# A change to a kernel

A Trainium2 kernel in raw Bass. Each change is traced through the code before it is run; then its result is given, and at the end why.

## The inputs

From the reference program:

~~~python
D_MODEL = 1024
BATCH = 1
SEQ = 256
DEPTH = 2
CHUNK = 64
HEAD_DIM = 64
ROT_DIM = HEAD_DIM // 4
ROPE_THETA = 500000.0
N_HEADS_A = 6
N_HEADS_B = 5
N_HEADS_C = 5
WIDTH_A = N_HEADS_A * HEAD_DIM
WIDTH_B = N_HEADS_B * HEAD_DIM
WIDTH_C = N_HEADS_C * HEAD_DIM
MIX_WIDTH = WIDTH_A + WIDTH_B + WIDTH_C
IDX_HEADS = 8
IDX_DIM = 64
TOPK_MAX = 256
PREV_CHUNKS = 8
BAND = (PREV_CHUNKS + 1) * CHUNK
REL_CLIP = 128
Q_BLOCK = 128
N_BRANCH = 3
FFN_HIDDEN = -(-8 * D_MODEL // (3 * 256)) * 256
RMS_EPS = 1e-6
FORGET_BIAS_LO = 2.0
FORGET_BIAS_HI = 6.0
SPLIT_SIZES = (WIDTH_A, WIDTH_A, WIDTH_A, IDX_HEADS * IDX_DIM, IDX_DIM, IDX_HEADS,
               3 * WIDTH_B, 3 * WIDTH_C, N_HEADS_C, N_BRANCH * D_MODEL)
IN_WIDTH = sum(SPLIT_SIZES)
N_MIXERS = 2
MOBA_HEADS = 16
MOBA_BLOCK = 256
MOBA_TOPK = 3
MOBA_Q_CHUNK = 32
DIL_GROUPS = ((128, 1), (512, 4), (2048, 16))
DIL_HEADS_PER_GROUP = 4
DIL_HEADS = DIL_HEADS_PER_GROUP * len(DIL_GROUPS)
DIL_BLOCK = 128
def setup_inputs(seed=0):
    out = dict(first_inputs(seed))
    for name, value in second_inputs(seed + 1).items():
        if name != "x":
            out[name + "_2"] = value
    return out
def setup_inputs(seed=0):
    import zlib
    import numpy as np
    out = dict(_drawn_inputs(seed))
    spreads = {}
    factors = {'ada_b': 3.32, 'norm1_g': 3.155}
    for name, (base, spread) in spreads.items():
        noise = np.random.default_rng([zlib.crc32(name.encode()), seed]).standard_normal(out[name].shape)
        drawn = base * np.exp(spread * noise) if base else spread * noise
        out[name] = __import__('jax').numpy.asarray(drawn.astype(out[name].dtype))
    for name, factor in factors.items():
        out[name] = (out[name] * factor).astype(out[name].dtype)
    return out
~~~

## The kernel

This version passes the check below. Parts that the changes do not touch are left out, as marked.

~~~python
from contextlib import ExitStack
import numpy as np
import concourse.bass as bass
from concourse import mybir
F32 = mybir.dt.float32
F32R = mybir.dt.float32r
I32 = mybir.dt.int32
ALU = mybir.AluOpType
ACT = mybir.ActivationFunctionType
AX_X = mybir.AxisListType.X
P = 128
S = 256
NT = S // P
D = 1024
KT = D // P
CW = 512
DEPTH = 2
DH = 64
CHUNK = 64
HA, HB, HC, HI = 6, 5, 5, 8
FFN = 2816
DFF = 4096
# ... lines 23 to 27 left out
RMS_EPS, LN_EPS = 1e-6, 1e-5
# ... lines 29 to 40 left out
FC = QC + 3 * HC * DH
GATE = FC + HC
# ... lines 43 to 47 left out
NH = 4
NV = 5
UNIT_K = 2
def constants():
# ... lines 52 to 54 left out
    parts = [("ident", np.eye(P)), ("ones", np.ones((P, P)))]
# ... lines 56 to 61 left out
    parts.append(("inv", np.tile(inv.astype(np.float32)[None], (P, 1))))
# ... lines 63 to 67 left out
    parts.append(("eps", np.tile(np.array([[RMS_EPS, LN_EPS]]), (P, 1))))
    for g, (window, dil) in enumerate(DIL):
        parts.append((f"dil{g}", np.where((d >= 0) & (d <= window) & (d % dil == 0), 0.0, NEG)))
    at, cols = {}, 0
    for name, a in parts:
        at[name] = (cols, cols + a.shape[1])
# ... lines 74 to 77 left out
        self.sem, self.name, self.known, self.new = sem, name, book[0], book[1]
# ... lines 79 to 83 left out
    def at(self, event):
        return self.known[self.name, event] if self.known else 1
def plan():
    chunks, stream = [], []
    count = {"w": 0, "ada": 0, "vec": 0}
    pair = [0]
    def chunk(key, src, row0, ktiles, col0, ncols, steps=None):
        c = dict(key=key, kind="gemm", pair=pair[0] % 2, ncols=ncols, units=[])
        pair[0] += 1
        for k0 in range(0, ktiles, UNIT_K):
            n = min(UNIT_K, ktiles - k0)
            u = dict(kind="w", index=count["w"], n=n, ncols=ncols, src=(src, row0 + k0 * P, n, col0, ncols))
            u["tiles"] = [[(k0 + i, i)] for i in range(n)] if steps is None else steps[k0 // UNIT_K]
            count["w"] += 1
            c["units"].append(u)
        chunks.append(c)
        return c
    def vec(name, src, col0, ncols=CW):
        v = dict(kind="vec", index=count["vec"], name=name, src=(src, col0, ncols), ncols=ncols)
        count["vec"] += 1
        return v
    def ada(l, c):
        units = []
# ... lines 107 to 175 stand in the diff
    out += [dict(kind="B", h=h, q=QB + h * DH, k=KB + h * DH, v=VB + h * DH, o=(HA + h) * DH) for h in range(HB)]
    out += [dict(kind="C", h=h, q=QC + h * DH, k=KC + h * DH, v=VC + h * DH, o=(HA + HB + h) * DH) for h in range(HC)]
    out += [dict(kind="A", h=h, q=QA + h * DH, k=KA + h * DH, v=VA + h * DH, o=h * DH) for h in range(HA)]
    return out
def heads_two(i):
    n = (MOBA_H, DIL_H)[i]
    kind = "MD"[i]
    return [dict(kind=kind, h=h, q=h * DH, k=(n + h) * DH, v=(2 * n + h) * DH, o=h * DH) for h in range(n)]
# ... lines 184 to 186 left out
def program(nc, ctx, dram, out, cat, book):
    chunks, stream = plan()
    by_key = {c["key"]: c for c in chunks}
    vec_of = {i["name"]: i for i in stream if i["kind"] == "vec"}
    ring = [i for i in stream if i["kind"] != "vec"]
    for n, i in enumerate(ring):
# ... lines 193 to 196 left out
    def place(name, shape, dt=F32, at=None):
# ... lines 198 to 204 left out
    X, _ = place("x_rows", [P, NT, D])
    O, _ = place("o_rows", [P, NT, D])
    HT, _ = place("turned", [P, KT + 1, 2, S], F32R)
    RAW, _ = place("raw_units", [P, NR, UNIT_K, CW])
    HI_, _ = place("hi_units", [P, NH, UNIT_K, CW], F32R)
    LO, _ = place("lo_units", [P, NH, UNIT_K, CW], F32R)
    VEC, _ = place("row_vectors", [P, NV, CW])
    PROJ, union = place("proj_rows", [P, NT, PROJ_W])
    GATES, _ = place("gate_rows", [P, NT, 3 * D])
    MOD, _ = place("mod_rows", [P, 6 * D])
    AT, _ = place("turned_wide", [P, DFF // P, 2, S], F32R, at=union)
    TG, _ = place("ffn_tanh", [P, 2, NT, CW], at=union + FFN // P * 2 * S * 4)
    RT, _ = place("mlp_relu", [P, 2, NT, CW], at=union + DFF // P * 2 * S * 4)
    QKV, _ = place("qkv_rows", [P, NT, 3 * D], at=union)
    RTMP, _ = place("rotary_tmp", [P, 2, CW], at=union + DFF // P * 2 * S * 4)
    QKV_END = union + NT * 3 * D * 4
    QKT2, _ = place("qk_turned_2", [DH, 3, 2 * S], at=QKV_END)
    PT2, _ = place("probs_turned_2", [P, 3, 3 * P], at=QKV_END + 3 * 2 * S * 4)
    SM, _ = place("scores", [P, 3, 3 * P])
    PT, _ = place("probs_turned", [P, 2, 3 * P])
    QKT, _ = place("qk_turned", [DH, 2, 2 * S])
    KIT, _ = place("idx_keys_turned", [DH, S])
    IDX, _ = place("idx_scores", [P, 3 * P])
    MB, _ = place("bias_masks", [P, HB, S])
    CM, cm_at = place("forget_masks", [P, HC, 3 * P])
    LB, _ = place("logf_wide", [P, NT, P])
    n_const = cat["eps"][1]
    CON, _ = place("constants", [P, n_const])
    DILM, _ = place("dilated_masks", [P, 3, S], at=cm_at)
    SMALL, _ = place("small", [P, 420])
    SQ = SM[:, :, :].rearrange("p a b -> p (a b)")[:, 0:NT * CW].rearrange("p (t n) -> p t n", t=NT)
    POS, _ = place("positions_int", [P, NT], I32)
    RB, _ = place("rel_rows", [DEPTH * HB, 2 * REL + 1], at=cm_at)
    RE, _ = place("rel_extended", [DEPTH * HB, 3 * P], at=cm_at + 2048)
    assert max(top) <= nc.sbuf_usable_end, (max(top), nc.sbuf_usable_end)
    scratch = nc.dram_tensor("rel_scratch", [DEPTH * HB, 3 * P], F32)
    def con(name):
        a, b = cat[name]
        return CON[:, a:b]
# ... lines 244 to 255 left out
    BANK = [ctx.enter_context(nc.psum_tensor(f"bank{i}", [P, CW], F32)) for i in range(8)]
    SB_ = (4, 5)
# ... lines 258 to 262 left out
    def sem(name):
        return ctx.enter_context(nc.semaphore(name))
# ... lines 265 to 268 left out
    x_in, c_in, pos_in, const_in, rel_in = (sem(n) for n in ("x_in", "c_in", "pos_in", "const_in", "rel_in"))
    scratch_in, dil_in, out_in = sem("scratch_in"), sem("dil_in"), sem("out_in")
# ... lines 271 to 273 left out
    unit_used = signal("unit_used")
# ... lines 275 to 281 left out
    rows = signal("rows")
# ... lines 283 to 301 left out
    def vec_ready(e, name):
        v = vec_of[name]
        e.wait_ge(vec_in[v["index"] % NV], 16 * (v["index"] // NV + 1))
        return VEC[:, v["index"] % NV, 0:v["ncols"]]
    vectors = [i for i in stream if i["kind"] == "vec"]
    def freed_by(vec):
        what, *ix = vec["name"]
        if what in ("ada_b", "b_in", "b_gate"):
            return drained, ({"ada_b": "ada", "b_in": "proj", "b_gate": "gate"}[what], *ix)
# ... lines 311 to 313 left out
    def _(sp):
# ... lines 315 to 317 left out
        for item in stream:
# ... lines 319 to 329 left out
            if old is not None and old["kind"] == "w":
                sp.wait_ge(lo_ready.sem, lo_ready.at(old["index"]))
            elif old is not None:
                sp.wait_ge(ada_used.sem, ada_used.at(old["index"]))
            if item["kind"] == "ada":
                l, c, i = item["l"], item["c"], item["i"]
                ada_seen += 1
                if ada_seen == KT:
                    sp.dma_start(X[:, :, :], dram["x"][0].rearrange("(t p) d -> p t d", p=P)).then_inc(x_in, 16)
                src = dram["ada_w"][l].rearrange("(p k) n -> p k n", p=P)[:, i * UNIT_K:(i + 1) * UNIT_K, c * CW:(c + 1) * CW]
                sp.dma_start(RAW[:, item["slot"], :, :], src).then_inc(raw_in[item["slot"]], 16)
            else:
                src, row0, n, col0, ncols = item["src"]
                a = tile_rows(src)[row0:row0 + n * P, col0:col0 + ncols].rearrange("(k p) n -> p k n", p=P)
                key = item["index"]
                if key == dil_at:
                    sp.wait_ge(masked.sem, masked.at((DEPTH - 1, HI + HB + HC - 1)))
# ... lines 347 to 354 left out
    def _(pool):
        for u in (i for i in ring if i["kind"] == "w"):
            s, n, w = u["index"] % NH, u["n"], u["ncols"]
            pool.wait_ge(hi_ready.sem, hi_ready.at(u["index"]))
            pool.tensor_tensor(LO[:, s, 0:n, 0:w], RAW[:, u["slot"], 0:n, 0:w], HI_[:, s, 0:n, 0:w].bitcast(F32),
                               ALU.subtract).then_inc(lo_ready.sem, lo_ready.mark(u["index"]))
    @block.tensor
    def _(pe):
        todo = [c for c in chunks]
        def pair_free(c):
            if c["before"][0] == "mi":
                pe.wait_ge(act_side.sem, act_side.at(("relu", *c["before"][1:])))
            else:
                pe.wait_ge(drained.sem, drained.at(c["before"]))
        def unit(c, i, A):
            u = c["units"][i]
            if i == 0 and c["before"] is not None:
                pair_free(c)
            pe.wait_ge(lo_ready.sem, lo_ready.at(u["index"]))
            s, w = u["index"] % NH, u["ncols"]
            nt = [(a, b) for tile in u["tiles"] for a, b in tile]
            for t in range(NT):
                for m, (a, b) in enumerate(nt):
                    xs = A[:, a, :, t * P:(t + 1) * P]
                    passes = ((0, HI_), (0, LO), (1, HI_))
                    for q, (part, W) in enumerate(passes):
                        ins = pe.matmul(BANK[2 * c["pair"] + t][:, 0:w], xs[:, part, :], W[:, s, b, 0:w],
                                        start=(i == 0 and m == 0 and q == 0),
                                        stop=(i == len(c["units"]) - 1 and m == len(nt) - 1 and q == 2))
            ins.then_inc(unit_used.sem, unit_used.mark(u["index"]))
        def ada_sum(c):
            _, l, n = c["key"]
# ... lines 387 to 393 stand in the diff
                c = todo.pop(0)
                if c["kind"] == "ada":
                    ada_sum(c)
                else:
                    for i in range(len(c["units"])):
                        unit(c, i, A)
        def turn(tag, src, groups, n, ready, ntiles=KT):
            g = groups[n]
            if n >= 2:
                pe.wait_ge(turned_lo.sem, turned_lo.at((tag, groups[n - 2])))
            signal_, event = ready(g)
            pe.wait_ge(signal_.sem, signal_.at(event))
            for t in range(NT):
                for j in range(min(2, ntiles - 2 * g)):
# ... lines 408 to 417 stand in the diff
                    pe.wait_ge(turned_lo.sem, turned_lo.at((tag, n - 1)))
                    unit(c, n - 1, A)
        def wide(tag, n, name):
            c = todo.pop(0)
            last = n - 1
            width = (FFN - last * CW if name == "ffo" else CW) // P
            for i in range(len(c["units"])):
                if i == 2 * last - 2:
                    turn_ffn(pe, turned, turned_lo, rows, drained, tag, last, width, BANK, TQ, TP, O, con)
                pe.wait_ge(turned_lo.sem, turned_lo.at((tag, i // 2, 1)))
                unit(c, i, AT)
            gemms(AT, until=(name,))
        def attention(tag, heads, src, weave, pipe):
            real = lambda h: 0 <= h < len(heads) and heads[h]["kind"] != "I"
            for k in range(len(heads) + pipe["weigh"]):
                h = k - pipe["score"]
                if 0 <= h < len(heads):
# ... lines 435 to 439 left out
                    bank = BANK[SB_[h % 2]]
# ... lines 441 to 446 left out
                if k < len(heads):
# ... lines 448 to 452 left out
                    for col, at in ((hd["q"], 0), (hd["k"], S))[:2 if with_k else 1]:
                        for t in range(NT):
                            ins = pe.transpose(BANK[pipe["tq"][k % n_tq]][0:DH, at + t * P:at + (t + 1) * P],
                                               src[:, t, col:col + DH], con("ident"))
# ... lines 457 to 459 left out
                if real(h):
                    bank = BANK[pipe["tp"][h % n_tp]]
# ... lines 462 to 464 left out
                    pe.matmul(bank[:, 384:448], pt[:, 0:P], src[:, 0, v:v + DH], start=True, stop=True)
                    pe.matmul(bank[:, 448:512], pt[:, P:2 * P], src[:, 0, v:v + DH], start=True, stop=False)
                    pe.matmul(bank[:, 448:512], pt[:, 2 * P:3 * P], src[:, 1, v:v + DH], start=False, stop=True)\
# ... lines 468 to 470 left out
                if real(h):
                    pe.wait_ge(exped.sem, exped.at((tag, h)))
                    if real(h - n_tp):
                        pe.wait_ge(head_out.sem, head_out.at((tag, h - n_tp)))
                    bank = BANK[pipe["tp"][h % n_tp]]
                    for at, cols in ((0, slice(S, S + P)), (P, slice(0, P)), (2 * P, slice(P, S))):
# ... lines 477 to 485 stand in the diff
            def weave(k, l=l):
                if k >= 1 and 2 <= k < 2 + HC + 1:
                    forget_products(l, k - 2)
                if k >= GATE_STEP and todo[0]["key"][0:2] == ("gate", l):
                    c = todo[0]
# ... lines 491 to 498 stand in the diff
                    lf = LF.rearrange("p (t h) -> p t h", t=NT)
                    pe.matmul(BANK[TP][:, 0:HC], con("tri0")[:, 0:P], lf[:, 0, :], start=True, stop=True)
                    pe.matmul(BANK[TP][:, HC:2 * HC], con("tri0")[:, P:S], lf[:, 0, :], start=True, stop=False)
                    pe.matmul(BANK[TP][:, HC:2 * HC], con("tri1")[:, P:S], lf[:, 1, :], start=False, stop=True)\
                        .then_inc(forget.sem, forget.mark((l, "cols")))
                    return
                pe.wait_ge(rows.sem, rows.at(("logf_wide", l, c - 1)))
                pe.matmul(BANK[TP][:, 0:S], LB[:, 0, :], con("tri0"), start=True, stop=False)
                pe.matmul(BANK[TP][:, 0:S], LB[:, 1, :], con("tri1"), start=False, stop=True)\
                    .then_inc(forget.sem, forget.mark((l, c - 1)))
            attention(l, heads, PROJ, weave, ONE)
            def branch(cc, b):
                assert todo[0]["key"] == ("branch", l, cc, b)
                c = todo.pop(0)
                for i in range(len(c["units"])):
                    unit(c, i, HT)
            tag, order = ("o", l), (3, 2, 1, 0)
            kinds = {3: HI + HB + HC - 1, 2: len(heads) - 1, 1: len(heads) - 1, 0: len(heads) - 1}
            ready = lambda g: (head_out, (l, kinds[g]))
            turn(tag, O, order, 0, ready)
            turn(tag, O, order, 1, ready)
            turn(tag, O, order, 2, ready)
            pe.wait_ge(rows.sem, rows.at(("halves", l)))
            branch(0, "C")
            turn(tag, O, order, 3, ready)
            pe.wait_ge(turned_lo.sem, turned_lo.at((tag, 1)))
            branch(0, "B")
            pe.wait_ge(turned_lo.sem, turned_lo.at((tag, 0)))
            branch(0, "A")
            branch(1, "C")
            ready = lambda g: (rows, ("y", l, g // 2))
            turn(("y", l), O, range(4), 0, ready)
            turn(("y", l), O, range(4), 1, ready)
            branch(1, "B")
            branch(1, "A")
            turn_and_start(("y", l), O, ready, AT, turned_before=2)
            gemms(AT, until=("wout",))
            turn_and_start(("n2", l), O, lambda g: (rows, ("h", ("n2", l), g // 2)), HT)
            n_ff = -(-FFN // CW)
            for j in range(n_ff):
                if j < n_ff:
                    for what in ("ffg", "ffu"):
                        if (what, j) != ("ffg", 0):
                            c = todo.pop(0)
# ... lines 543 to 552 stand in the diff
            start = (lambda g: (vec_used, ("final_g", g // 2))) if i == 0 else (lambda g: (vec_used, ("ln_mlp_b", 0, g // 2)))
            turn_and_start(("x", i), X, start, HT)
            gemms(HT, until=("qkv",))
            pe.wait_ge(drained.sem, drained.at(("qkv", i, -(-3 * len(heads) * DH // CW) - 1)))
            attention(("two", i), heads, QKV, lambda k: None, TWO)
            turn_and_start(("o2", i), O, lambda g: (rows, "weighted") if i else (head_out, (("two", 0), len(heads) - 1 if g else 3)),
                           HT, len(heads) * DH // P)
            gemms(HT, until=("wo",))
            turn_and_start(("m", i), X, lambda g: (vec_used, ("ln_mix_b", i, g // 2)), HT)
            for j in range(DFF // CW):
                if j:
                    c = todo.pop(0)
                    for u in range(len(c["units"])):
                        unit(c, u, HT)
                    turn_ffn(pe, turned, turned_lo, rows, drained, ("a2", i), j - 1, CW // P, BANK, TQ, TP, O, con)
            wide(("a2", i), DFF // CW, "mo")
        assert not todo
    last_unit = {c["key"]: c["units"][-1]["index"] for c in chunks if c["kind"] == "gemm"}
    def product_ready(e, key):
# ... lines 572 to 579 stand in the diff
        w_units = [i for i in ring if i["kind"] == "w"]
        done = [0]
        def prep(upto):
            while done[0] < min(upto, len(w_units)):
                u = w_units[done[0]]
                s, n, w = u["index"] % NH, u["n"], u["ncols"]
                raw_ready(act, u)
                if u["index"] >= NH:
                    act.wait_ge(unit_used.sem, unit_used.at(u["index"] - NH))
                act.activation(HI_[:, s, 0:n, 0:w], RAW[:, u["slot"], 0:n, 0:w], ACT.Copy)\
                    .then_inc(hi_ready.sem, hi_ready.mark(u["index"]))
                done[0] += 1
        def prep_chunk(key, ahead=NH):
            prep(last_unit[key] + 1 + ahead)
        def turn_hi(tag, A, ntiles=KT, order=None, part=slice(None)):
            for m, g in list(enumerate(order or range(-(-ntiles // 2))))[part]:
                n = min(2, ntiles - 2 * g)
                act.wait_ge(turned.sem, turned.at((tag, g)))
                act.activation(A[:, 2 * g:2 * g + n, 0, :], BANK[(TQ, TP)[m % 2]][:, 0:n * S].rearrange("p (k s) -> p k s", k=n),
                               ACT.Copy).then_inc(turned_hi.sem, turned_hi.mark((tag, g)))
        def turn_hi_ffn(tag, j, n):
            for t in range(NT):
                act.wait_ge(turned.sem, turned.at((tag, j, t)))
                act.activation(AT[:, 4 * j:4 * j + n, 0, t * P:(t + 1) * P], BANK[(TQ, TP)[t]][:, 0:n * P].rearrange("p (k s) -> p k s", k=n),
                               ACT.Copy).then_inc(turned_hi.sem, turned_hi.mark((tag, j, t)))
        def squares(tag, half, event):
# ... lines 606 to 612 left out
            ins.then_inc(act_side.sem, act_side.mark(("squares", tag, half)))
        def root(tag, eps, scale, src):
            act.activation(NMR[:, 0:1], con("eps")[:, 0:1], ACT.Sqrt).then_inc(act_chain.sem, act_chain.mark(("table", tag)))
            act.wait_ge(rows.sem, rows.at(("var", tag)))
# ... lines 617 to 620 left out
        def attention(tag, heads, weave, pipe):
            for k in range(len(heads) + pipe["score"]):
# ... lines 623 to 640 left out
                if h >= 0 and heads[h]["kind"] == "I":
# ... lines 642 to 644 left out
                    act.activation(SM[:, h % N_SM, :], BANK[SB_[h % 2]][:, 0:3 * P], ACT.Relu)\
# ... lines 646 to 653 left out
        def bias_rows(l):
            for h in range(HB):
                rel = bass.AP(scratch, (l * HB + h) * 3 * P, [[1, P], [1, S]])
                act.dma_start(MB[:, h, :], rel).then_inc(bias_in[h], 16)
        act.dma_start(RB[:, :], dram["rel_bias"].rearrange("l h r -> (l h) r")).then_inc(rel_in, 16)
        act.dma_start(POS[:, :], dram["positions"].rearrange("b (t p) -> (b p) t", p=P),
                      allow_slow_non_contiguous=True).then_inc(pos_in, 16)
        act.wait_ge(c_in, 16)
        act.activation(CT, COND, ACT.Tanh, scale=0.5).then_inc(act_side.sem, act_side.mark("cond"))
        for what, dst in (("sin", SIN), ("cos", COS)):
            act.wait_ge(rows.sem, rows.at(what))
# ... lines 665 to 672 stand in the diff
        prep(NH)
# ... lines 674 to 679 stand in the diff
            act.activation(ZE, ZA, ACT.Exp).then_inc(act_side.sem, act_side.mark(("ze", l)))
            act.wait_ge(rows.sem, rows.at(("zu", l)))
            act.activation(ZL, ZU, ACT.Ln).then_inc(act_side.sem, act_side.mark(("zl", l)))
            first = by_key[("gate", l, 0)]["units"][0]["index"]
            def gate_tanh(j, l=l):
                act.wait_ge(drained.sem, drained.at(("gate", l, j)))
                act.activation(GATES[:, :, j * CW:(j + 1) * CW], GATES[:, :, j * CW:(j + 1) * CW], ACT.Tanh, scale=0.5)\
                    .then_inc(act_side.sem, act_side.mark(("gate", l, j)))
            def weave(k, l=l):
                prep(first + min(max(k - GATE_STEP, 0) + 1, 4 * N_GATE) + 3)
# ... lines 690 to 692 left out
            prep_chunk(("gate", l, N_GATE - 1))
            if (len(heads_one()) + ONE["score"] - 1 - 6 - GATE_STEP) // 4 < N_GATE - 1:
                gate_tanh(N_GATE - 1)
            if l + 1 < DEPTH:
                act.wait_ge(masked.sem, masked.at((l, HI + HB - 1)))
                bias_rows(l + 1)
            turn_hi(("o", l), HT, order=(3, 2, 1, 0))
            for cc in range(2):
                for b in "CBA":
                    prep_chunk(("branch", l, cc, b), 3)
# ... lines 703 to 711 left out
            for j in range(n_ff):
# ... lines 713 to 715 left out
                for t in range(NT):
                    if j >= 2:
                        act.wait_ge(drained.sem, drained.at(("ffu", l, j - 2)))
# ... lines 719 to 733 left out
        for i in range(2):
# ... lines 735 to 739 left out
            if i == 1:
                act.wait_ge(rows.sem, rows.at("group_max"))
# ... lines 742 to 748 left out
            for j in range(DFF // CW):
                prep_chunk(("mi", i, j))
                banks = product_ready(act, ("mi", i, j))
                if j >= 2:
                    act.wait_ge(rows.sem, rows.at(("a2", i, j - 2)))
# ... lines 754 to 765 left out
    def _(dve):
# ... lines 767 to 781 left out
        ada_units = [(n, i) for n, i in enumerate(ring) if i["kind"] == "ada"]
        ada_done = [0]
        ada_pending = []
        def ada_upto(n):
            while ada_done[0] < len(ada_units) and ada_units[ada_done[0]][0] < n:
                _, u = ada_units[ada_done[0]]
                ada_done[0] += 1
                cols = slice(u["c"] * CW, (u["c"] + 1) * CW)
                raw_ready(dve, u)
                for k in range(UNIT_K):
                    kt = u["i"] * UNIT_K + k
                    if kt == 0:
                        link(v.tensor_scalar(MOD[:, cols], RAW[:, u["slot"], k, :], COND[:, kt:kt + 1], None, ALU.mult))
                        continue
                    ins = v.scalar_tensor_tensor(MOD[:, cols], RAW[:, u["slot"], k, :], COND[:, kt:kt + 1], MOD[:, cols], ALU.mult, ALU.add)
                    if k < UNIT_K - 1:
                        link(ins)
                tell(ins, ada_used, u["index"])
        def ada_drain(key):
            _, l, c = key
            cols = slice(c * CW, (c + 1) * CW)
            b = vec_ready(dve, ("ada_b", l, c))
            bank = product_ready(dve, key)[0]
            tell(v.tensor_tensor(MOD[:, cols], bank[:, :], b, ALU.add), drained, key)
            name = {2: "norm1_g", 3: "norm1_g", 8: "norm2_g", 9: "norm2_g"}.get(c)
            if name:
                name = (name, l, c - 2 if c < 6 else c - 8)
                g = vec_ready(dve, name)
                tell(v.scalar_tensor_tensor(MOD[:, cols], MOD[:, cols], 1.0, g, ALU.add, ALU.mult), vec_used, name)
        order = [c["key"] for c in chunks]
        def before(key):
# ... lines 813 to 816 left out
        def after(key):
            i = order.index(key) + 1
            while i < len(order) and order[i][0] == "ada":
                ada_upto(1 + max(n for n, u in ada_units if (u["l"], u["c"]) == order[i][1:]))
                ada_drain(order[i])
                i += 1
        def turn_lo(tag, A, ntiles=KT, order=None, part=slice(None)):
            for m, g in list(enumerate(order or range(-(-ntiles // 2))))[part]:
                n = min(2, ntiles - 2 * g)
                dve.wait_ge(turned_hi.sem, turned_hi.at((tag, g)))
                tell(v.tensor_tensor(A[:, 2 * g:2 * g + n, 1, :], BANK[(TQ, TP)[m % 2]][:, 0:n * S].rearrange("p (k s) -> p k s", k=n),
                                A[:, 2 * g:2 * g + n, 0, :].bitcast(F32), ALU.subtract),
                    turned_lo, (tag, g))
        def turn_lo_ffn(tag, j, n):
            for t in range(NT):
                dve.wait_ge(turned_hi.sem, turned_hi.at((tag, j, t)))
                tell(v.tensor_tensor(AT[:, 4 * j:4 * j + n, 1, t * P:(t + 1) * P], BANK[(TQ, TP)[t]][:, 0:n * P].rearrange("p (k s) -> p k s", k=n),
                                AT[:, 4 * j:4 * j + n, 0, t * P:(t + 1) * P].bitcast(F32), ALU.subtract),
                    turned_lo, (tag, j, t))
        def scaled(half, coef):
            for t in range(NT):
                cols = slice(half * CW, (half + 1) * CW)
                ins = v.tensor_tensor(O[:, t, cols], X[:, t, cols], MOD[:, coef + half * CW:coef + (half + 1) * CW], ALU.mult)
            link(ins)
        def root_of_squares(tag):
            for half in range(2):
                dve.wait_ge(act_side.sem, act_side.at(("squares", tag, half)))
# ... lines 844 to 852 stand in the diff
                                                 MOD[:, shift + half * CW:shift + (half + 1) * CW], ALU.mult, ALU.add)
                say(ins, ("h", tag, half))
        def attention(tag, heads, mask_of, weave, pipe, outputs, late=None):
            for k in range(len(heads) + pipe["weigh"]):
                weave(k)
                h = k - pipe["score"]
                if 0 <= h < len(heads):
                    hd = heads[h]
                    if hd["kind"] == "I":
                        dve.wait_ge(exped.sem, exped.at((tag, h)))
                        for t, cols in ((1, slice(0, S)), (0, slice(S, S + P))):
                            acc = IDX[:, cols]
                            if h == 0:
                                prev = con("band")[:, 0:S] if t else con("band")[:, P:S]
# ... lines 867 to 892 left out
        def scaled_output(tag):
            def put(h, hd, bank):
                m = 2 * h
                dve.wait_ge(exped.sem, exped.at((tag, h)))
                link(v.reciprocal(RR[:, m:m + 2], RS[:, m:m + 2]))
                dve.wait_ge(headed.sem, headed.at((tag, h)))
                tell(v.tensor_tensor(O[:, :, hd["o"]:hd["o"] + DH], bank[:, 384:512].rearrange("p (t d) -> p t d", t=NT),
                                RR[:, m:m + 2].unsqueeze(2).to_broadcast([P, NT, DH]), ALU.mult),
                    head_out, (tag, h))
# ... lines 902 to 908 left out
        say(v.tensor_copy(RE[:, S:3 * P], RB[:, 2 * REL:2 * REL + 1].to_broadcast([DEPTH * HB, P])), "rel")
# ... lines 910 to 912 left out
        for t in range(NT):
            link(v.tensor_scalar(ANG[:, 8 * t:8 * t + 8], con("inv"), POSF[:, t:t + 1], None, ALU.mult))
# ... lines 915 to 921 left out
        link(v.scalar_tensor_tensor(RED, KR, -c1, ANG, ALU.mult, ALU.add))
        link(v.scalar_tensor_tensor(RED, KR, -c2, RED, ALU.mult, ALU.add))
        link(v.scalar_tensor_tensor(RED, KR, -c3, RED, ALU.mult, ALU.add))
        pi_in = float(np.nextafter(np.float32(np.pi), np.float32(0)))
        say(v.tensor_scalar(SIN, RED, pi_in, -pi_in, ALU.min, ALU.max), "sin")
        link(v.tensor_scalar(KR, RED, float(np.pi / 2), -float(two_pi), ALU.is_gt, ALU.mult))
# ... lines 928 to 944 stand in the diff
            def rope(col, n, l):
                for t in range(NT):
                    hv = PROJ[:, t, col:col + n * DH].rearrange("p (h d) -> p h d", d=DH)
                    x1, x2 = hv[:, :, 0:8], hv[:, :, 8:16]
                    cs = COS[:, 8 * t:8 * t + 8].unsqueeze(1).to_broadcast([P, n, 8])
# ... lines 950 to 957 left out
            for j in range(N_PROJ):
                key = ("proj", l, j)
                n = min(CW, PROJ_W - j * CW)
                before(key)
                b = vec_ready(dve, ("b_in", l, j))
# ... lines 963 to 978 left out
            dve.wait_ge(rows.sem, rows.at(("zu", l)))
# ... lines 980 to 985 left out
            dve.wait_ge(rows.sem, rows.at(("logf", l)))
            def logf_wide(c, l=l):
                for t in range(NT):
                    ins = v.tensor_scalar(LB[:, t, :], con("ones"), LF[:, t * HC + c:t * HC + c + 1], None, ALU.mult)
# ... lines 990 to 1014 left out
            def late(k, l=l):
# ... lines 1016 to 1036 left out
            def branch_out(cc, b):
# ... lines 1038 to 1041 left out
                dve.wait_ge(act_side.sem, act_side.at(("gate", l, j)))
# ... lines 1043 to 1055 left out
            turn_lo(("o", l), HT, order=o_order, part=slice(0, 2))
            link(v.tensor_copy(HT[64:128, KT, :, :], HT[64:128, 5, :, :].bitcast(F32)))
            say(v.memset(HT[64:128, 5, :, :].bitcast(F32), 0.0), ("halves", l))
            turn_lo(("o", l), HT, order=o_order, part=slice(2, 4))
# ... lines 1060 to 1062 left out
            turn_lo(("y", l), AT, part=slice(0, 2))
            branch_out(1, "B")
            branch_out(1, "A")
            turn_lo(("y", l), AT, part=slice(2, 4))
            def add_to_x(key, gain, factor, tmp_of, event, coef):
                cc = key[-1]
                before(key)
                banks = product_ready(dve, key)
                for t in range(NT):
                    ins = v.scalar_tensor_tensor(tmp_of(t), banks[t][:, :], factor, MOD[:, gain + cc * CW:gain + (cc + 1) * CW], ALU.mult, ALU.mult)
                tell(ins, drained, key)
                for t in range(NT):
# ... lines 1075 to 1085 stand in the diff
            for j in range(n_ff):
                n = min(CW, FFN - j * CW)
                kg, ku = ("ffg", l, j), ("ffu", l, j)
                before(kg)
                banks = product_ready(dve, kg)
                dve.wait_ge(act_side.sem, act_side.at(("tg", l, j)))
# ... lines 1092 to 1097 stand in the diff
                banks = product_ready(dve, ku)
                for t in range(NT):
                    ins = v.scalar_tensor_tensor(O[:, t, (j % 2) * CW:(j % 2) * CW + n], TG[:, j % 2, t, 0:n], 0.5, banks[t][:, 0:n], ALU.mult, ALU.mult)
                tell(ins, drained, ku)
                after(ku)
            turn_lo_ffn(("a", l), n_ff - 1, (FFN - (n_ff - 1) * CW) // P)
            for cc in range(2):
                add_to_x(("ffo", l, cc), 5 * D, 1.0, lambda t: TG[:, 0, t, :], ("end", l), D if l + 1 < DEPTH else None)
        def vec_free(name, ins):
            tell(ins, vec_used, name)
        root_of_squares("final")
        for half in range(2):
            g = vec_ready(dve, ("final_g", half))
            for t in range(NT):
                xs = X[:, t, half * CW:(half + 1) * CW]
                ins = v.scalar_tensor_tensor(xs, xs, RR[:, t:t + 1], g, ALU.mult, ALU.mult)
            vec_free(("final_g", half), ins)
# ... lines 1115 to 1139 left out
        for i in range(2):
# ... lines 1141 to 1169 left out
            else:
# ... lines 1171 to 1178 left out
                n2 = 4 * NT
# ... lines 1180 to 1217 left out
def turn_ffn(pe, turned, turned_lo, rows, drained, tag, j, n, BANK, TQ, TP, O, con):
    signal_, event = (drained, ("ffu", tag[1], j)) if tag[0] == "a" else (rows, (*tag, j))
# ... lines 1220 to 1227 left out
def unit_index(key):
    chunks, _ = plan()
# ... lines 1230 to 1234 left out
def traced(nc, arrays, cat, book):
    dram = {}
    for name, a in arrays.items():
        short = name.removeprefix("in_").removesuffix("_2")
        dram[short] = nc.dram_tensor(name, a.shape, mybir.dt.from_np(a.dtype), kind="ExternalInput").ap()
# ... lines 1240 to 1242 left out
def kernel(**inputs):
# ... lines 1244 to 1248 left out
    values = {}
# ... lines 1250 to 1252 left out
~~~

## The check

Each version is built for the chip and then run in the instruction-level simulator with its race detector on. The run must end, and the outputs must be finite and agree with the reference within bounds. A version can fail by a data race, a semaphore race, a deadlock, NaN or inf, wrong values, a read of memory that it has not written, or a refusal by the build. The simulator fills memory that was never written with NaN and refuses most reads of bytes that still belong to an earlier tile.

## Change 1, to the kernel above

~~~diff
--- before.py
+++ after.py
@@ -107,69 +107,111 @@
         for i in range(KT // UNIT_K):
             units.append(dict(kind="ada", index=count["ada"], l=l, c=c, i=i))
             count["ada"] += 1
-        ch = dict(key=("ada", l, c), kind="ada", pair=pair[0] % 2, units=units)
-        pair[0] += 1
+        return dict(key=("ada", l, c), kind="ada", units=units)
+    def ada_vecs(l, c):
         vs = [vec(("ada_b", l, c), ("ada_b", l), c * CW)]
         if c in (2, 3):
             vs.append(vec(("norm1_g", l, c - 2), ("norm1_g", l), (c - 2) * CW))
         if c in (8, 9):
             vs.append(vec(("norm2_g", l, c - 8), ("norm2_g", l), (c - 8) * CW))
-        return ch, vs, units
-    def put_ada(l, c):
-        ch, vs, units = ada(l, c)
-        chunks.append(ch)
-        stream.extend(vs)
-        stream.extend(units)
-    def put(vs, *args, **kw):
-        c = chunk(*args, **kw)
-        stream.extend(vs)
-        stream.extend(c["units"])
-    for c in range(4):
-        put_ada(0, c)
+        return vs
+    def put(c, vec_args=None):
+        stream.extend(c["units"][:-1])
+        if vec_args:
+            stream.append(vec(*vec_args))
+        stream.append(c["units"][-1])
+    def phase(parts, adas, summed=True):
+        units = [(l, c, n) for l, c in adas for n in range(KT // UNIT_K)]
+        made = {}
+        total = sum(-(-args[3] // UNIT_K) for _, args in parts)
+        seen = sent = 0
+        for vec_args, args in parts:
+            done = []
+            c = chunk(*args)
+            for n, u in enumerate(c["units"]):
+                if vec_args and n == len(c["units"]) - 1:
+                    stream.append(vec(*vec_args))
+                stream.append(u)
+                seen += 1
+                while sent * total < seen * len(units) and sent < len(units):
+                    l, a, i = units[sent]
+                    if i == 0:
+                        made[l, a] = ada(l, a)
+                    last_ = i == KT // UNIT_K - 1
+                    if last_ and summed:
+                        stream.extend(ada_vecs(l, a))
+                    stream.append(made[l, a]["units"][i])
+                    if last_:
+                        done.append(made[l, a])
+                    sent += 1
+            if summed:
+                chunks.extend(done)
+        return list(made.values())
+    for c in (2, 3, 0):
+        a = ada(0, c)
+        chunks.append(a)
+        stream.extend(a["units"])
+        stream.extend(ada_vecs(0, c))
+    last_shift = ada(0, 1)
+    chunks.append(last_shift)
     for l in range(DEPTH):
+        start = len(stream)
+        parts = []
         for j in range(N_PROJ):
             n = min(CW, PROJ_W - j * CW)
-            put([vec(("b_in", l, j), ("b_in", l), j * CW, n)], ("proj", l, j), ("w_in", l), 0, KT, j * CW, n)
-            if j % 2 == 1:
-                put_ada(l, 4 + j // 2)
+            parts.append(((("b_in", l, j), ("b_in", l), j * CW, n), (("proj", l, j), ("w_in", l), 0, KT, j * CW, n)))
+        phase(parts, [(l, c) for c in ((4, 5, 6, 7), (8, 9, 10, 11))[l]])
+        if l == 0:
+            at = [n for n in range(start, len(stream)) if stream[n]["kind"] == "w"][1] + 1
+            stream[at:at] = last_shift["units"] + ada_vecs(0, 1)
+        parts = []
         for j in range(N_GATE):
-            put([vec(("b_gate", l, j), ("b_in", l), GATE + j * CW)], ("gate", l, j), ("w_in", l), 0, KT, GATE + j * CW, CW)
-            if j % 2 == 0 or j == 3:
-                put_ada(l, {0: 8, 2: 9, 3: 10, 4: 11}[j])
+            parts.append(((("b_gate", l, j), ("b_in", l), GATE + j * CW), (("gate", l, j), ("w_in", l), 0, KT, GATE + j * CW, CW)))
+        late = phase(parts, [(0, 8), (0, 9)] if l == 0 else [], summed=False)
         for cc in range(D // CW):
             for b, k0, kn, st in (("C", 5, 3, [[[(8, 0)], [(6, 1)]], [[(7, 0)]]]),
                                   ("B", 3, 3, [[[(3, 0)], [(4, 1)]], [[(5, 0)]]]),
                                   ("A", 0, 3, [[[(0, 0)], [(1, 1)]], [[(2, 0)]]])):
-                put([], ("branch", l, cc, b), ("w_branch", l), k0 * P, kn, cc * CW, CW, steps=st)
+                put(chunk(("branch", l, cc, b), ("w_branch", l), k0 * P, kn, cc * CW, CW, steps=st))
+        for a in late:
+            stream.extend(ada_vecs(*a["key"][1:]))
         for cc in range(D // CW):
-            put([], ("wout", l, cc), ("w_out", l), 0, KT, cc * CW, CW)
+            put(chunk(("wout", l, cc), ("w_out", l), 0, KT, cc * CW, CW))
+            if cc == 0:
+                chunks.extend(late)
+        parts = []
         for j in range(-(-FFN // CW)):
             n = min(CW, FFN - j * CW)
-            put([], ("ffg", l, j), ("w_ffn_in", l), 0, KT, j * CW, n)
-            put([], ("ffu", l, j), ("w_ffn_in", l), 0, KT, FFN + j * CW, n)
-            if l + 1 < DEPTH and 1 <= j <= 4:
-                put_ada(l + 1, j - 1)
+            parts.append((None, (("ffg", l, j), ("w_ffn_in", l), 0, KT, j * CW, n)))
+            parts.append((None, (("ffu", l, j), ("w_ffn_in", l), 0, KT, FFN + j * CW, n)))
+        phase(parts, [(0, 10), (0, 11)] + [(1, c) for c in range(8)] if l == 0 else [])
         for cc in range(D // CW):
-            put([], ("ffo", l, cc), ("w_ffn_out", l), 0, FFN // P, cc * CW, CW)
+            put(chunk(("ffo", l, cc), ("w_ffn_out", l), 0, FFN // P, cc * CW, CW))
     stream.extend(vec(("final_g", h), ("final_g",), h * CW) for h in range(2))
     for i in range(2):
         heads = (MOBA_H, DIL_H)[i]
         w = 3 * heads * DH
         for j in range(-(-w // CW)):
             n = min(CW, w - j * CW)
-            put([], ("qkv", i, j), (("moba_w_qkv", "dil_w_qkv")[i],), 0, KT, j * CW, n)
+            put(chunk(("qkv", i, j), (("moba_w_qkv", "dil_w_qkv")[i],), 0, KT, j * CW, n))
         for cc in range(2):
-            put([], ("wo", i, cc), (("moba_w_o", "dil_w_o")[i],), 0, heads * DH // P, cc * CW, CW)
+            put(chunk(("wo", i, cc), (("moba_w_o", "dil_w_o")[i],), 0, heads * DH // P, cc * CW, CW))
         stream.extend(vec((v, i, h), (v, i), h * CW) for h in range(2) for v in ("ln_mix_g", "ln_mix_b"))
         for j in range(DFF // CW):
-            put([], ("mi", i, j), ("mlp_w_in", i), 0, KT, j * CW, CW)
+            put(chunk(("mi", i, j), ("mlp_w_in", i), 0, KT, j * CW, CW))
         for cc in range(2):
-            put([], ("mo", i, cc), ("mlp_w_out", i), 0, DFF // P, cc * CW, CW)
+            put(chunk(("mo", i, cc), ("mlp_w_out", i), 0, DFF // P, cc * CW, CW))
         stream.extend(vec((v, i, h), (v, i), h * CW) for h in range(2) for v in ("ln_mlp_g", "ln_mlp_b"))
+    for n, v in enumerate(v for v in stream if v["kind"] == "vec"):
+        v["index"] = n
+    for kind in ("ada", "w"):
+        for n, u in enumerate(u for u in stream if u["kind"] == kind):
+            u["index"] = n
     last = {}
     for c in chunks:
-        c["before"] = last.get(c["pair"])
-        last[c["pair"]] = c["key"]
+        place = c["pair"] if c["kind"] == "gemm" else ("ada", c["key"][2] % 2)
+        c["before"] = last.get(place)
+        last[place] = c["key"]
     return chunks, stream
 def heads_one():
     out = [dict(kind="I", h=h, q=QI + h * DH, k=KI) for h in range(HI)]
@@ -387,7 +429,7 @@
             if c["before"] is not None:
                 pair_free(c)
             pe.wait_ge(ada_used.sem, ada_used.at(c["units"][-1]["index"]))
-            pe.matmul(BANK[2 * c["pair"]][:, :], con("ones"), MOD[:, n * CW:(n + 1) * CW],
+            pe.matmul(BANK[SB_[n % 2]][:, :], con("ones"), MOD[:, n * CW:(n + 1) * CW],
                       start=True, stop=True).then_inc(product.sem, product.mark(c["key"]))
         def gemms(A, n=None, until=None):
             while todo and (todo[0]["key"][0] in until or todo[0]["kind"] == "ada"):
@@ -408,10 +450,15 @@
                     ins = pe.transpose(BANK[(TQ, TP)[n % 2]][:, (j * NT + t) * P:(j * NT + t + 1) * P],
                                        src[:, t, (2 * g + j) * P:(2 * g + j + 1) * P], con("ident"))
             ins.then_inc(turned.sem, turned.mark((tag, g)))
-        def turn_and_start(tag, src, ready, A, ntiles=KT, turned_before=0):
+        def sums():
+            while todo and todo[0]["kind"] == "ada":
+                ada_sum(todo.pop(0))
+        def turn_and_start(tag, src, ready, A, ntiles=KT, turned_before=0, between=None):
             n_groups = -(-ntiles // 2)
             c = todo.pop(0)
             for n in range(n_groups + 1):
+                if between and n == 2:
+                    ada_sum(between)
                 if turned_before <= n < n_groups:
                     turn(tag, src, range(n_groups), n, ready, ntiles)
                 if n:
@@ -477,9 +524,10 @@
                         ins = pe.transpose(bank[:, at:at + P], SM[:, h % N_SM, cols], con("ident"))
                     ins.then_inc(p_in_psum.sem, p_in_psum.mark((tag, h)))
         pe.wait_ge(const_in, 16)
-        gemms(None, until=())
+        for c in range(3):
+            ada_sum(todo.pop(0))
         for l in range(DEPTH):
-            turn_and_start(("n1", l), O, lambda g: (rows, ("h", ("n1", l), g // 2)), HT)
+            turn_and_start(("n1", l), O, lambda g: (rows, ("h", ("n1", l), g // 2)), HT, between=todo.pop(0) if l == 0 else None)
             gemms(HT, until=("proj",))
             heads = heads_one()
             pe.wait_ge(drained.sem, drained.at(("proj", l, N_PROJ - 1)))
@@ -491,8 +539,6 @@
                     unit(c, (k - GATE_STEP) % 4, HT)
                     if (k - GATE_STEP) % 4 == 3:
                         todo.pop(0)
-                        while todo[0]["kind"] == "ada":
-                            ada_sum(todo.pop(0))
             def forget_products(l, c):
                 if c == 0:
                     pe.wait_ge(rows.sem, rows.at(("logf", l)))
@@ -543,10 +589,9 @@
                             assert c["key"] == (what, l, j)
                             for i in range(len(c["units"])):
                                 unit(c, i, HT)
+                        sums()
                         if what == "ffg" and j:
                             turn_ffn(pe, turned, turned_lo, rows, drained, ("a", l), j - 1, min(CW, FFN - (j - 1) * CW) // P, BANK, TQ, TP, O, con)
-                    while todo[0]["kind"] == "ada":
-                        ada_sum(todo.pop(0))
             wide(("a", l), n_ff, "ffo")
         for i in range(2):
             heads = heads_two(i)
@@ -572,8 +617,8 @@
         c = by_key[key]
         if c["kind"] == "ada":
             e.wait_ge(product.sem, product.at(key))
-        else:
-            e.wait_ge(unit_used.sem, unit_used.at(last_unit[key]))
+            return [BANK[SB_[key[2] % 2]]]
+        e.wait_ge(unit_used.sem, unit_used.at(last_unit[key]))
         return [BANK[2 * c["pair"] + t] for t in range(NT)]
     @block.scalar
     def _(act):
@@ -665,8 +710,6 @@
             act.activation(dst, dst, ACT.Sin).then_inc(act_side.sem, act_side.mark(what))
         act.wait_ge(rows.sem, rows.at("rel"))
         act.dma_start(scratch[:, :], RE[:, :]).then_inc(scratch_in, 16)
-        act.wait_ge(scratch_in, 16)
-        bias_rows(0)
         act.wait_ge(x_in, 16)
         for half in range(2):
             squares(("n1", 0), half, (act_side, "cond"))
@@ -674,6 +717,9 @@
         for l in range(DEPTH):
             rms_root(("n1", l))
             turn_hi(("n1", l), HT)
+            if l == 0:
+                act.wait_ge(scratch_in, 16)
+                bias_rows(0)
             for j in range(N_PROJ):
                 prep_chunk(("proj", l, j))
             act.wait_ge(rows.sem, rows.at(("nabs", l)))
@@ -844,9 +890,8 @@
             say(v.tensor_tensor(STAT[:, 0:NT], STAT[:, 0:NT], STAT[:, 2:2 + NT], ALU.add), ("var", tag))
             dve.wait_ge(act_side.sem, act_side.at(("root", tag)))
             link(v.reciprocal(RR[:, 0:NT], RSTD))
-        def h_rows(tag, shift):
-            root_of_squares(tag)
-            for half in range(2):
+        def h_rows(tag, shift, halves=range(2)):
+            for half in halves:
                 for t in range(NT):
                     cols = slice(half * CW, (half + 1) * CW)
                     ins = v.scalar_tensor_tensor(O[:, t, cols], O[:, t, cols], RR[:, t:t + 1],
@@ -928,17 +973,27 @@
         link(v.scalar_tensor_tensor(RED, RED, float(np.pi / 2), KR, ALU.add, ALU.add))
         say(v.tensor_scalar(COS, RED, pi_in, -pi_in, ALU.min, ALU.max), "cos")
         v.memset(HT[0:64, KT, :, :].bitcast(F32), 0.0)
-        for c in range(4):
-            ada_upto(KT // UNIT_K * (c + 1))
-            if c:
-                ada_drain(("ada", 0, c - 1))
-        ada_drain(("ada", 0, 3))
-        dve.wait_ge(x_in, 16)
-        for half in range(2):
-            scaled(half, D)
+        for n, c in enumerate((2, 3, 0)):
+            ada_upto(KT // UNIT_K * (n + 1))
+            if n:
+                ada_drain(("ada", 0, (2, 3, 0)[n - 1]))
+                if n == 1:
+                    dve.wait_ge(x_in, 16)
+                scaled(n - 1, D)
+        root_of_squares(("n1", 0))
+        ada_drain(("ada", 0, 0))
         for l in range(DEPTH):
-            h_rows(("n1", l), 0)
-            turn_lo(("n1", l), HT)
+            if l == 0:
+                h_rows(("n1", l), 0, (0,))
+                turn_lo(("n1", l), HT, part=slice(0, 2))
+                ada_upto(1 + max(n for n, u in ada_units if (u["l"], u["c"]) == (0, 1)))
+                ada_drain(("ada", 0, 1))
+                h_rows(("n1", l), 0, (1,))
+                turn_lo(("n1", l), HT, part=slice(2, 4))
+            else:
+                root_of_squares(("n1", l))
+                h_rows(("n1", l), 0)
+                turn_lo(("n1", l), HT)
             if l == 0:
                 dve.wait_ge(act_side.sem, act_side.at("cos"))
             tmp = SM[:, :, :].rearrange("p a b -> p (a b)")
@@ -1075,11 +1130,12 @@
                     xs = X[:, t, cc * CW:(cc + 1) * CW]
                     ins = v.tensor_tensor(xs, xs, tmp_of(t), ALU.add)
                 say(ins, ("x", event, cc))
+                after(key)
                 if coef is not None:
                     scaled(cc, coef)
-                after(key)
             for cc in range(2):
                 add_to_x(("wout", l, cc), 2 * D, 0.5, lambda t: GATES[:, t, D:D + CW], ("mid1", l), 4 * D)
+            root_of_squares(("n2", l))
             h_rows(("n2", l), 3 * D)
             turn_lo(("n2", l), HT)
             n_ff = -(-FFN // CW)
@@ -1092,6 +1148,7 @@
                 for t in range(NT):
                     ins = v.scalar_tensor_tensor(TG[:, j % 2, t, 0:n], TG[:, j % 2, t, 0:n], 1.0, banks[t][:, 0:n], ALU.add, ALU.mult)
                 tell(ins, drained, kg)
+                after(kg)
                 if j:
                     turn_lo_ffn(("a", l), j - 1, CW // P)
                 before(ku)
~~~

### Trace

1. The diff in order.
 - `plan()`: ada chunks lose their GEMM pair. Their weight units are spread between the w units by `phase`, `last_shift` (ada 0,1) is spliced after the second proj w unit, vectors move near the end of their chunk, indices are renumbered, and `before` gets an `("ada", parity)` place.
 - `ada_sum` and `product_ready`: the sum moves to `BANK[SB_[n % 2]]`, banks 4 and 5.
 - PE: `sums()`, `between=`, three opening sums; the ada loop leaves the gate weave and moves in the FFN loop.
 - ACT: `bias_rows(0)` and its `scratch_in` wait move behind `turn_hi(("n1", 0))`.
 - DVE: `h_rows` loses `root_of_squares` and gains `halves`; the opening and the layer-0 n1 code are split; `after(kg)` is added; `after(key)` moves before `scaled`.

2. Could an ada sum in bank 4 or 5 collide with attention scores? In layer 0, proj has 8 chunks (columns up to `GATE` = 1152+512+64+8+960+960+5 = 3661) of 4 units, so `total` = 32 against 16 ada units. The condition sends one at seen = 1, 3, ..., 31. The sixteenth lies in chunk 7, so (0,7) is summed after proj 7 and before attention. Its drain in bank 5 comes from `after(("proj",0,7))`. ACT enters attention only after `("zu", l)`, a DVE event built from the forget columns that proj 7 produces. Whether QKT copies follow it depends on left-out lines; nothing printed opens a race here.

3. Do the late sums (0,8) and (0,9) arrive in time? They are appended after `wout` 0. `gemms(AT, until=("wout",))` takes them, and the DVE's `after(key)` drains both before `scaled(0, 4*D)` because the two lines were swapped. Attention has finished with banks 4 and 5 by then, since PE waited on `head_out` of the last heads in order to turn O. Order holds.

4. Is a MOD column overwritten while it is needed? During layer 0's FFN, c = 0..7 of layer 1 are written. Columns 2*D (c 4,5) were last read in `wout`, and 3*D (c 6,7) in `h_rows(("n2",0))`. The 5*D gain is c 10,11 of layer 0, and those columns are rewritten for layer 1 only in the next proj phase, after `ffo`. The DVE stream puts these in order.

5. Vector slots: the opening loads five vectors (ada_b 2, norm1_g 0, ada_b 3, norm1_g 1, ada_b 0), indices 0 to 4. Index 5 is ada_b(0,1), reusing slot 0, which is freed by the drain of (0,2). Index 6, b_in 0, needs norm1_g 0, used right after. Neither waits on later work.

6. Now the raw ring at the start. Ring positions by hand: 0..11 are the units of c = 2, 3, 0. Then u0 = 12, ada(0,4) unit 0 = 13, u1 = 14, the `last_shift` units = 15..18, u2 = 19, ada(0,4) unit 1 = 20, u3 = 21. SP issues in this order. For a reused slot it waits for its old owner: `lo_ready` for w, `ada_used` for ada.

7. Who consumes 13 and 15..18? On DVE the opening calls `ada_upto(KT // UNIT_K * (n + 1))`, at most 12, so only positions 0..11. The next step is `root_of_squares(("n1", 0))`, which holds `dve.wait_ge(act_side.sem, act_side.at(("root", tag)))`. Only after that, `h_rows` half 0 and `turn_lo` part 0:2 does `ada_upto(1 + max(...))` for (0,1) consume 13 and 15..18. `ada_drain(("ada",0,0))` consumes no raw unit.

8. Who produces `("root", ("n1",0))`? ACT, in `rms_root(("n1", l))` inside `for l in range(DEPTH)`. The line between `squares(("n1", 0), ...)` and that loop is `prep(NH)`, with NH = 4. It runs `raw_ready(act, u)` for u0, u1, u2 and u3, so ACT must see position 21 loaded before it can compute the root. In the old stream u0..u3 were consecutive, with no ada unit between them.

9. Can SP load 21 first? With slots taken cyclically, position 21 reuses the slot of 21 − NR. If NR is 8 or less, some position up to 21 needs the release of 13 or later ada units: for NR = 8 position 21 needs 13, and for NR = 5 position 18 needs 13, position 20 needs 15 and 21 needs 16. Those are the DVE releases of step 7. If NR is 9 or more, the oldest owner is at most 12, which is u0, released by Pool.

10. NR is left out, but `place` bounds it. In KiB: X 8, O 8, HT 18, HI_ 16, LO 16, VEC 10, PROJ at least 28.6, GATES 24, MOD 24 make 152.6. SM 4.5, PT 3, QKT 4, KIT 1, IDX 1.5, MB 5, CM 7.5, LB 1 add 27.5. SMALL is 1.6, and CON is at least ident, ones, band, tri0 and tri1, about 4. The sum is near 186 without RAW. The Trainium skill's SBUF page gives about 208 KiB usable per partition after the descriptor scratch. About 22 KiB is left, and one RAW slot takes 2·512·4 = 4 KiB, so NR is 5 at most.

11. The trip at NR = 5. Positions 0..11 are consumed, then u0, 13, u1, 15 and 16 are loaded; u0 and u1 go through ACT and Pool without needing `unit_used`, as their indices are below NH. Position 17 takes the slot of u0. Position 18 needs the slot of 13, whose `ada_used` is not raised. SP stops there, and u2 at 19 is never issued. ACT waits in `prep(NH)` for u2; DVE waits for `root` from ACT; SP waits for `ada_used` from DVE. The three waits form a cycle, independent of timing.

12. Remaining places. In the gate phase, ada units follow gate units 1, 4, 7, ..., and ACT's weave preps ahead; with the same small ring g4 needs the ada unit after g0 released. The DVE lines are left out, so this stays open. The delayed `bias_rows(0)` is read only in attention and still waits on `scratch_in`. `turn_and_start(between=...)` sums (0,1) at n = 2, before turning groups 2 and 3, matching DVE's half 1; that order would hold if it were reached.

13. Weighing: banks, MOD and vector slots hold up on the printed lines. The opening cycle SP → DVE → ACT → SP is met first and does not depend on the schedule. The doubt is the left-out NR and slot rule, with space arithmetic giving NR at most 5 where 9 would be required. The forecast is a hang.

Verdict before the run: it deadlocks (chance of passing: 17 in 100).

### Result

The version deadlocked.

~~~text
DeadlockException: Deadlock detected!
simulate(): machine quiescent with 43 timeline(s) still parked — deadlock:
  core 0 I-10607: parked on SemWait { wait: SyncWait { sync_type: semaphore, id: 104, ant_name: Some("raw_in4"), wait_mode: sem_ge_imm, wait_value: Some(64), wait_reg: None }, receive_overhead_ns: 8 }
  core 0 I-123: parked on SemWait { wait: SyncWait { sync_type: semaphore, id: 126, ant_name: Some("ada_used"), wait_mode: sem_ge_imm, wait_value: Some(13), wait_reg: None }, receive_overhead_ns: 0 }
  core 0 I-13035: parked on SemWait { wait: SyncWait { sync_type: semaphore, id: 134, ant_name: Some("act_side"), wait_mode: sem_ge_imm, wait_value: Some(6), wait_reg: None }, receive_overhead_ns: 7 }
[cut]
~~~

## Trying a fix

Steps 8 and 11 found it: ACT awaits u2 at 19, the fourth load of raw_in4; SP needs ada_used 13; DVE needs act_side 6. Early prep must stop at u1, preserving the split shift. Spread units likely block proj, gate and FFN preparation alike; DVE must release them before waiting.

~~~diff
--- before.py
+++ after.py
@@ -714,5 +714,5 @@
         for half in range(2):
             squares(("n1", 0), half, (act_side, "cond"))
-        prep(NH)
+        prep(2)
         for l in range(DEPTH):
             rms_root(("n1", l))
@@ -867,4 +867,6 @@
                 ada_drain(order[i])
                 i += 1
+        def ada_ahead(key):
+            ada_upto(ring.index(by_key[key]["units"][-1]) + NR)
         def turn_lo(tag, A, ntiles=KT, order=None, part=slice(None)):
             for m, g in list(enumerate(order or range(-(-ntiles // 2))))[part]:
@@ -900,4 +902,7 @@
         def attention(tag, heads, mask_of, weave, pipe, outputs, late=None):
             for k in range(len(heads) + pipe["weigh"]):
+                if tag == 0:
+                    g = min(max(k - GATE_STEP, 0), 4 * N_GATE - 1)
+                    ada_upto(ring.index(by_key[("gate", 0, g // 4)]["units"][g % 4]))
                 weave(k)
                 h = k - pipe["score"]
@@ -1015,4 +1020,5 @@
                 n = min(CW, PROJ_W - j * CW)
                 before(key)
+                ada_ahead(key)
                 b = vec_ready(dve, ("b_in", l, j))
                 banks = product_ready(dve, key)
@@ -1122,4 +1128,5 @@
             def add_to_x(key, gain, factor, tmp_of, event, coef):
                 cc = key[-1]
+                ada_ahead(key)
                 before(key)
                 banks = product_ready(dve, key)
@@ -1144,4 +1151,5 @@
                 kg, ku = ("ffg", l, j), ("ffu", l, j)
                 before(kg)
+                ada_ahead(kg)
                 banks = product_ready(dve, kg)
                 dve.wait_ge(act_side.sem, act_side.at(("tg", l, j)))
@@ -1150,4 +1158,5 @@
                 tell(ins, drained, kg)
                 after(kg)
+                ada_ahead(ku)
                 if j:
                     turn_lo_ffn(("a", l), j - 1, CW // P)
~~~

With u0 and u1 alone prepared early, ACT reaches root; DVE then releases 13 before SP needs its slot for 18, and u2 follows turn_hi. The added releases take only units whose slots earlier preparation frees, on MOD columns already past use. The risk is in left-out code: the gate weave, the ACT order in FFN, and vector release. A second hidden stall there is the main doubt. Chance of passing: 66 in 100.

The patched version passed the check.

The run confirms that the opening stall is gone; the patched version was not run on a chip. `prep(2)` answers the message. The `ada_upto` and `ada_ahead` hunks rest on a guess at left-out lines; no run shows their "must", so they may add order. "before SP needs its slot for 18" is not ensured: SP may park there until DVE releases 13. Preparing u2 and u3 before the n1 turns is given up.

## Why change 1 failed

The deciding rule comes from the code: each queue runs in program order, and a slot is refilled only after its old owner is released. A prefetch issued ahead of an event may thus ask only for loads that need no release behind that event. In the starting kernel u0 to u3 were consecutive, so the same `prep(NH)` was safe. A chip would hang too.

The trace in hindsight. Steps 6 to 11 decided it, and they hold. The slot count was left out of the print and rested on the sum in step 10 (about 186 KiB, 4 KiB per slot); the message confirms five, since 64 on `raw_in4` is position 19 only with that count. The wait on `act_side` at 6 agrees with step 8, on the order of the printed marks. The gate-phase doubt left open in step 12 is not settled by the patched version, which adds releases there. No second fault showed.

To carry over. When units of two consumers are interleaved in one load ring, recount for each early prefetch which older slots must be freed first, and check that the engine freeing them does not itself wait for an event the prefetching engine issues later.
